# A change to a kernel

A Trainium2 kernel in Tile. Each change is traced through the code before it is run; then its result is given, and at the end why.

## The inputs

From the reference program:

~~~python
D_MODEL = 2048
BATCH = 1
SEQ = 256
DEPTH = 2
CHUNK = 64
EXPAND = 2
D_INNER = EXPAND * D_MODEL
HEAD_DIM = 128
N_HEADS = D_INNER // HEAD_DIM
N_LEFT_CHUNKS = 8
BAND = (N_LEFT_CHUNKS + 1) * CHUNK
REL_CLIP = 256
N_REL = 2 * REL_CLIP + 1
Q_BLOCK = 128
N_A_LAYERS = DEPTH // 2
N_B_LAYERS = DEPTH - N_A_LAYERS
EPS = 1e-6
NEG_INF = -1e30
N_META = 16
D_MIX = D_MODEL
CONV_W = D_MIX // 4
CONV_K = 31
HEAD_DIM_2 = 64
N_HEADS_2 = (D_MIX // 2) // HEAD_DIM_2
N_KV = 4
GROUP = N_HEADS_2 // N_KV
ATT_W = N_HEADS_2 * HEAD_DIM_2
KV_W = N_KV * HEAD_DIM_2
WINDOW = 128
BLOCK = 128
ROT_DIM = HEAD_DIM_2 // 4
ROPE_THETA = 500000.0
LRU_W = D_MIX // 4
LRU_HEADS = 8
LRU_HEAD_DIM = LRU_W // LRU_HEADS
LRU_CONV_K = 4
LRU_C = 8.0
IN_WIDTHS = (CONV_W, CONV_W, CONV_W,
             ATT_W, KV_W, KV_W, ATT_W,
             LRU_W, LRU_W)
IN_TOTAL = sum(IN_WIDTHS)
OUT_IN = CONV_W + ATT_W + LRU_W
LN_EPS = 1e-5
DEEPNORM_ALPHA = (2.0 * DEPTH) ** 0.25
NEG_INF_2 = -1e30
def setup_inputs(seed=0):
    out = dict(first_inputs(seed))
    for name, value in second_inputs(seed + 1).items():
        if name != "x":
            out[name + "_2"] = value
    return out
def setup_inputs(seed=0):
    import zlib
    import numpy as np
    out = dict(_drawn_inputs(seed))
    spreads = {}
    factors = {'a_norm': 8.0,
     'a_rel_bias': 8.0,
     'kv_norm': 8.0,
     'f_w': 2.912,
     'b_norm': 8.0,
     'final_norm': 2.888,
     'ln_in_g_2': 2.863,
     'conv_dw_b_2': 8.0,
     'conv_ln_g_2': 52.633,
     'conv_ln_b_2': 52.553,
     'conv_pw_b_2': 38.531,
     'attn_sinks_2': 48.367,
     'lru_conv_b_2': 8.0,
     'lru_ba_2': 200.0,
     'lru_bx_2': 64.0,
     'ln_in_b_2': 4.008}
    for name, (base, spread) in spreads.items():
        noise = np.random.default_rng([zlib.crc32(name.encode()), seed]).standard_normal(out[name].shape)
        drawn = base * np.exp(spread * noise) if base else spread * noise
        out[name] = __import__('jax').numpy.asarray(drawn.astype(out[name].dtype))
    for name, factor in factors.items():
        out[name] = (out[name] * factor).astype(out[name].dtype)
    return out
~~~

## The kernel

This version passes the check below. Parts that the changes do not touch are left out, as marked.

~~~python
import math
from contextlib import ExitStack
import numpy as np
import concourse.bass as bass
import concourse.tile as tile
from concourse import mybir
from concourse._compat import with_exitstack
F32 = mybir.dt.float32
F32R = mybir.dt.float32r
AF = mybir.ActivationFunctionType
ALU = mybir.AluOpType
AX = mybir.AxisListType
PSUM = bass.MemoryType.PSUM
DRAM = bass.MemoryType.DRAM
P = 128
S = 256
NM = 16
L = S + NM
LW = L + 2
HS = 8 * LW
NFIRST = 16
NI = 3
FIN = [(0, 2), (2, 4), (6, 2), (8, 4), (12, 2), (14, 2)]
# ... lines 24 to 30 stand in the diff
DI = 4096
NH = 32
SC_A = 128.0 ** -0.5
# ... lines 34 to 40 stand in the diff
_W = [("a_norm", 16), ("kv_norm", 16), ("b_norm", 16), ("final", 16), ("lng", 16), ("lnb", 16)]
for _l in range(2):
    _W += [(f"pg{_l}", 16), (f"pb{_l}", 16), (f"cw{_l}", 4 * N_CONV), (f"cb{_l}", 4), (f"clg{_l}", 4),
           (f"clb{_l}", 4), (f"pwb{_l}", 4), (f"rw{_l}", 16), (f"rb{_l}", 4), (f"ba{_l}", 4),
           (f"bx{_l}", 4), (f"lam{_l}", 4), (f"sink{_l}", 16), (f"sinkc{_l}", 4)]
COL = {}
_n = 0
for _k, _c in _W:
    COL[_k] = (_n, _c)
    _n += _c
NP_ = _n
class Estimate:
# ... lines 53 to 57 left out
    def box(ap):
# ... lines 59 to 61 left out
        lo = hi = f0
        for st, n in l[1:]:
            d = st * (n - 1)
            lo, hi = lo + min(d, 0), hi + max(d, 0)
        return ap.tensor.name, p0, p0 + l[0][1], lo, hi + 1
    def alloc(self, tag, bufs, t):
        r = self.ring.setdefault(tag, [])
        if len(r) >= bufs:
            self.base[t.tensor.name] = r[-bufs]
        r.append(t.tensor.name)
# ... lines 72 to 93 left out
    def cost(self, eng, op, out, ins, k):
# ... lines 95 to 111 left out
        if eng == "dve":
            two = sum(1 for i in ins if i.free_size() > 1) > 1
# ... lines 114 to 122 left out
class Lane:
    def __init__(self, est, eng, obj):
        self.est, self.eng, self.obj = est, eng, obj
    def __getattr__(self, op):
        fn = getattr(self.obj, op)
        def call(*a, **k):
# ... lines 129 to 133 left out
            est, e = self.est, self.eng
            est.start(e, ins, outs, est.cost(e, op, outs[0], ins, k))
            return fn(*a, **k)
        return call
class Pool:
    def __init__(self, est, pool, bufs=1):
        self.est, self.pool, self.bufs = est, pool, bufs
    def tile(self, shape, dtype, tag=None, name=None, **k):
        t = self.pool.tile(shape, dtype, **({"tag": tag} if tag else {}), name=name, **k)
        self.est.alloc((id(self), tag or name), k.get("bufs", self.bufs), t)
        return t
class Chunk:
    def __init__(self, mm, begin=None, evac=None, spawn=(), need=(), after=()):
        self.mm, self.begin, self.evac = mm, begin, evac
        self.spawn, self.need, self.after = spawn, need, after
class Prog:
    def __init__(self, nc, est, lanes, wstream, raw, hl):
        self.nc, self.est, self.ws, self.raw, self.hl = nc, est, wstream, raw, hl
        self.V, self.SA = lanes
        self.chunks, self.tasks, self.pending = [], [], []
        self.rawt, self.ht, self.loaded = {}, {}, 0
        self.ready, self.said, self.forced, self.later = {}, {}, False, []
    def add(self, c):
        self.chunks.append(c)
    def load(self, i):
        ci, h = divmod(i, 2)
        if ci >= len(self.chunks):
            return
        t = self.raw.tile([P, 1024], F32, tag="raw", name=f"raw{i}")
        self.nc.sync.dma_start(out=t, in_=self.ws[ci][:, 1024 * h:1024 * h + 1024])
        self.rawt[i] = t
    def ahead(self, i):
        while self.loaded <= i:
            self.load(self.loaded)
            self.loaded += 1
# ... lines 169 to 181 stand in the diff
    def spawn(self, g):
        self.tasks.append(g)
        self.ready[g] = self.est.done
        return g
    def advance(self, g):
        keep, self.est.done = self.est.done, 0.0
        said = next(g, "end")
        if self.est.done:
            self.ready[g] = self.est.done
        self.est.done = max(keep, self.est.done)
# ... lines 192 to 195 left out
    def step(self, force=False):
        clk = self.est.clk
        late = []
        for g in list(self.tasks):
            if self.said.get(g) == "fill":
                late.append(g)
# ... lines 202 to 212 left out
    def drain(self, names):
        n, named = 0, lambda: [g for g in self.tasks if g.gi_code.co_name in names]
        while named():
            e0 = dict(self.est.clk)
# ... lines 217 to 219 left out
            if e0 == self.est.clk:
# ... lines 221 to 223 left out
    def run(self):
        for i in range(LOOK + 1):
            self.prepare(i)
            self.high(i)
            if i < LOOK:
                self.low(i)
        for i in range(2 * len(self.chunks)):
            ci, h = divmod(i, 2)
            c = self.chunks[ci]
            self.high(i + LOOK + 1)
            self.low(i + LOOK)
            if h == 0:
                if c.need:
                    self.flush()
# ... lines 238 to 245 stand in the diff
                if c.evac:
                    self.pending.append(lambda c=c: (self.drain(c.after), c.evac()))
                for g in c.spawn:
                    self.pending.append(lambda g=g: self.spawn(g()))
        self.flush()
        self.forced = True
        while self.tasks:
            self.step(True)
    def flush(self):
        todo, self.pending, self.later = self.pending + self.later, [], []
        self.est.done = 0.0
        for e in todo:
            e()
@with_exitstack
def hybrid_kernel(ctx: ExitStack, tc: tile.TileContext, A: dict, stop=None, dump=None):
    nc = tc.nc
    ctx.enter_context(tc.manual_schedule())
# ... lines 263 to 269 stand in the diff
    pacc = ctx.enter_context(tc.tile_pool(name="pacc", bufs=3, space=PSUM))
    ps2 = scope.enter_context(tc.tile_pool(name="ps2", bufs=2, space=PSUM))
    ps1 = scope.enter_context(tc.tile_pool(name="ps1", bufs=1, space=PSUM))
    dram = ctx.enter_context(tc.tile_pool(name="dram", bufs=1, space=DRAM))
# ... lines 274 to 280 stand in the diff
        return [slot.tile([P, 8, LW], dt, tag=tag + c, name=name + c) for c in "ab"]
    def tk(b, kt, c0=0, c1=S):
        return b[kt // 8][:, kt % 8, c0:c1]
    X = new("s0", "X", F32)
    nc.sync.dma_start(out=pv, in_=A["pvec"])
    def x_load(k0):
        nc.sync.dma_start(out=X[k0 // 8][:, k0 % 8:k0 % 8 + 4, NM:L], in_=A["xT"][:, k0:k0 + 4])
    x_load(0)
# ... lines 289 to 292 left out
    V.memset(eps[:, 0:1], 1e-6)
    V.memset(eps[:, 1:2], 1e-5)
    SA.activation(out=ident[:, 0:1], in_=ones[:, 0:1], func=AF.Copy)
    fb = const.tile([32, 1], F32, name="fb")
    def late_consts():
        nc.sync.dma_start(out=ident, in_=A["ident"])
        nc.sync.dma_start(out=fb, in_=A["f_b"])
    def par(name, i, n=1):
# ... lines 301 to 350 stand in the diff
        to = ssum if to is None else to
        if first:
            SA.activation(out=to[:, c0:], in_=x, func=AF.Square)
            return
        t = com.tile([P, L], F32, tag="sq", name="sq", bufs=SQB)
        SA.activation(out=t[:, c0:], in_=x, func=AF.Square)
        V.tensor_tensor(out=to[:, c0:], in0=to[:, c0:], in1=t[:, c0:], op=ALU.add)
    def sq_acc2(x, first, c0, to):
        if first:
            SA.activation(out=to[:, c0:], in_=x, func=AF.Square)
            return lambda: None
        t = com.tile([P, L], F32, tag="sq", name="sq", bufs=SQB)
        SA.activation(out=t[:, c0:], in_=x, func=AF.Square)
        return lambda: V.tensor_tensor(out=to[:, c0:], in0=to[:, c0:], in1=t[:, c0:], op=ALU.add)
    rs_b = wk.tile([P, S], F32, tag="rs_b", name="rs_b")
    rs_c = wk.tile([P, 2], F32, tag="rs_c", name="rs_c")
    def rms_stats():
        ps = ps2.tile([P, 512], F32, tag="s", name="ps_st")
        TE.matmul(ps[:, :S], ones, ssum[:, NM:], start=True, stop=True)
        for t in range(2):
            TE.matmul(ps[:, S + t:S + t + 1], ssum[:, NM + 128 * t:NM + 128 * t + 128], ones[:, 0:1], start=True, stop=True)
        yield
        SA.activation(out=rs_b, in_=ps[:, :S], func=AF.Sqrt, scale=1.0 / DM, bias=eps[:, 0:1])
        SA.activation(out=rs_c, in_=ps[:, S:S + 2], func=AF.Sqrt, scale=1.0 / DM, bias=eps[:, 0:1])
        V.reciprocal(out=rs_b, in_=rs_b)
        V.reciprocal(out=rs_c, in_=rs_c)
    def gsplit(name, kt, x, h, lo):
# ... lines 378 to 384 stand in the diff
            for k0 in (4, 8, 12):
                x_load(k0)
                if k0 == 4:
                    prog.ahead(1)
# ... lines 389 to 395 stand in the diff
        part = [ssum[:, NM:], com.tile([P, L], F32, tag="sq", name="ssum1", bufs=SQB)[:, NM:]]
        for c in range(2):
            SA.activation(out=sq[c][:, :, NM:L], in_=X[c][:, :, NM:L], func=AF.Square)
            yield
            V.tensor_reduce(out=part[c], in_=sq[c][:, :, NM:L].rearrange("p k t -> p t k"), axis=AX.X, op=ALU.add)
        V.tensor_tensor(out=part[0], in0=part[0], in1=part[1], op=ALU.add)
# ... lines 402 to 426 stand in the diff
        TE.matmul(s[:, 0:128], q[:, i, 0:128], k[:, i, 0:128], start=True, stop=True)
        qs, ks = cur["qs"], cur["ks"]
        pair3(s[:, 128:384], qs[:, 0, i], qs[:, 1, i], ks[:, 0, i], ks[:, 1, i], True, True)
        return s
    def pair3(out, aH, aL, bH, bL, start, stop):
        TE.matmul(out, aH, bH, start=start, stop=False)
        TE.matmul(out, aH, bL, start=False, stop=False)
        TE.matmul(out, aL, bH, start=False, stop=stop)
    def split(key, x):
        t = cur[key] = wk.tile([P, 2] + list(x.shape[1:]), F32R, tag=key, name=key)
        SA.copy(out=t[:, 0], in_=x)
        return lambda: V.tensor_tensor(out=t[:, 1], in0=x, in1=t[:, 0].bitcast(F32), op=ALU.subtract)
    def softmax(s, add0, add1, op):
        e = wk.tile([P, 384], F32, tag="e", name="e", bufs=2)
        m = wk.tile([P, 6], F32, tag="m", name="m", bufs=4)
        V.tensor_tensor_reduce(out=e[:, 0:128], in0=s[:, 0:128], in1=add0, op0=op, op1=ALU.max, scale=1.0, scalar=-3.0e38, accum_out=m[:, 0:1])
        V.tensor_tensor_reduce(out=e[:, 128:384], in0=s[:, 128:384], in1=add1, op0=op, op1=ALU.max, scale=1.0, scalar=-3.0e38, accum_out=m[:, 1:2])
        V.tensor_scalar(out=m[:, 2:4], in0=m[:, 0:2], scalar1=-1.0, scalar2=None, op0=ALU.mult)
        SA.activation(out=e[:, 0:128], in_=e[:, 0:128], func=AF.Exp, bias=m[:, 2:3], scale=1.0, accum_out=m[:, 4:5])
        SA.activation(out=e[:, 128:384], in_=e[:, 128:384], func=AF.Exp, bias=m[:, 3:4], scale=1.0, accum_out=m[:, 5:6])
        V.reciprocal(out=m[:, 4:6], in_=m[:, 4:6])
        V.tensor_scalar(out=e[:, 0:128], in0=e[:, 0:128], scalar1=m[:, 4:5], scalar2=None, op0=ALU.mult)
        V.tensor_scalar(out=e[:, 128:384], in0=e[:, 128:384], scalar1=m[:, 5:6], scalar2=None, op0=ALU.mult)
        return e
    def transposes(e):
        t = ps1.tile([P, 512], F32, tag="t", name="t")
        for b in range(3):
            TE.transpose(t[:, 128 * b:128 * b + 128], e[:, 128 * b:128 * b + 128], ident)
        return t
    def pt_evac(t):
        pt = wk.tile([P, 128], F32, tag="pt", name="pt")
        h = split("pts", t[:, 0:256])
        SA.copy(out=pt, in_=t[:, 256:384])
        h()
        return pt
    def pv_mm(i, pt, v):
        o = ps2.tile([P, 512], F32, tag="o", name="o")
        d = slice(128 * i, 128 * i + 128)
        (v, vs), ps = v, cur["pts"]
# ... lines 466 to 468 left out
    def att_core(add, op):
        lo = [split("qs", cur["q"][:, :, 128:256]), split("ks", cur["k"])]
# ... lines 471 to 478 left out
        s1 = scores(1)
# ... lines 480 to 482 left out
        e1 = softmax(s1, *add[1], op)
        yield
        while "vnew" not in cur:
            yield
        v = cur.pop("vnew")
# ... lines 488 to 492 left out
        cur["o"] = o + [pv_mm(1, pt, v)]
    def bias_load(g):
        b = wk.tile([P, 2, S], F32, tag="bias", name="bias", bufs=2)
        t = A["rel"]
        src = bass.AP(tensor=t.tensor, offset=t.offset + 2 * g * 513 + 129, ap=[[1, P], [513, 2], [1, S]])
        nc.sync.dma_start(out=b, in_=src)
        GP.memset(b[0:64, :, 0:64], NEG)
        return b
    og = {}
    def att_a(g):
        def att_task():
            b = cur.pop("bias")
            if g + 1 < 16:
                cur["bias"] = bias_load(g + 1)
            yield from att_core([(b[:, i, 127::-1], b[:, i, 255::-1]) for i in range(2)], ALU.add)
        return att_task
    def gate_a(g):
        def gate_task():
            gt = cur["g"]
            SA.activation(out=gt, in_=gt, func=AF.Silu)
            yield
            while "o" not in cur:
                yield
# ... lines 516 to 528 stand in the diff
        mt = wk.tile([P, KT, NM], F32, tag="dec", name="mt", bufs=2)
        nc.sync.dma_start(out=mt, in_=A["meta"])
        for _ in range(4):
# ... lines 532 to 537 stand in the diff
        SA.activation(out=r[:, 0], in_=ps[:, 0:NM], func=AF.Copy, scale=1.0 / DM)
        V.tensor_tensor(out=mt, in0=mt, in1=r[:, 0:1].to_broadcast([P, KT, NM]), op=ALU.subtract)
        for c in range(2):
            SA.copy(out=X[c][:, :, 0:NM], in_=mt[:, 8 * c:8 * c + 8])
# ... lines 542 to 547 stand in the diff
        SA.activation(out=combm, in_=ps[:, 0:NM], func=AF.Sqrt, scale=1.0 / DM, bias=eps[:, 1:2])
        V.reciprocal(out=combm, in_=combm)
# ... lines 550 to 556 stand in the diff
        if g == 0:
            first = [c.evac for c in prog.chunks]
            for c in prog.chunks[:2]:
# ... lines 560 to 582 stand in the diff
        for i in range(2):
            fchunk(ogsrc, None, last=False, key=f"acc{i}")
        for i in range(2):
            fchunk(ogsrc, ev_x1(m + i), kt0=16, first=False, key=f"acc{i}", need=("gate_task", "att_task") if m + i == 0 else (),
                   spawn=[rms_stats] if m + i == 15 else [])
    if stop == "A":
        prog.run()
        for c in range(2):
# ... lines 591 to 607 stand in the diff
        V.tensor_scalar(out=z, in0=z, scalar1=fb, scalar2=None, op0=ALU.add)
        y = wk.tile([32, S], F32, tag="f1", name="fy")
        u = wk.tile([32, S], F32, tag="f2", name="fu")
        w = wk.tile([32, S], F32, tag="f3", name="fw")
        V.scalar_tensor_tensor(out=y, in0=z, scalar=-1.0, in1=z, op0=ALU.mult, op1=ALU.max)
        SA.activation(out=y, in_=y, func=AF.Exp, scale=-1.0)
        yield
        log1p(w, y, u)
        yield
        V.scalar_tensor_tensor(out=z, in0=z, scalar=0.0, in1=w, op0=ALU.min, op1=ALU.subtract)
        V.memset(u, 1.0)
        V.tensor_tensor_scan(out=y, data0=u, data1=z, initial=0.0, op0=ALU.mult, op1=ALU.add)
# ... lines 620 to 622 left out
        for j in range(2):
            TE.transpose(t[:, 32 * j:32 * j + 32], y[:, 128 * j:128 * j + 128], ident[0:32, 0:32])
        yield
        SA.copy(out=cumq.rearrange("p a b -> p (a b)"), in_=t[:, 0:64])
        cur["cb"] = cum_load(0)
    def log1p(out, y, u):
        V.tensor_scalar(out=u, in0=y, scalar1=1.0, scalar2=None, op0=ALU.add)
        SA.activation(out=out, in_=u, func=AF.Ln)
        V.scalar_tensor_tensor(out=y, in0=u, scalar=-1.0, in1=y, op0=ALU.add, op1=ALU.subtract)
        V.reciprocal(out=u, in_=u)
        V.tensor_tensor(out=y, in0=y, in1=u, op=ALU.mult)
        V.tensor_tensor(out=out, in0=out, in1=y, op=ALU.subtract)
    def cum_load(g):
        t = wk.tile([P, 2, S], F32, tag="bias", name="cb", bufs=2)
        nc.sync.dma_start(out=t, in_=cumd[2 * g:2 * g + 2, :].partition_broadcast(P))
        return t
    cmask = wk.tile([P, S], F32, tag="cmask", name="cmask")
    def att_b(g):
        def att_task():
            cb = cur.pop("cb")
            if g + 1 < 16:
                cur["cb"] = cum_load(g + 1)
            d = []
            for i in range(2):
                x = wk.tile([P, 384], F32, tag="dec", name="dec", bufs=2)
                c0, c1 = cumq[:, 0, 2 * g + i:2 * g + i + 1], cumq[:, 1, 2 * g + i:2 * g + i + 1]
                V.scalar_tensor_tensor(out=x[:, 0:128], in0=cb[:, i, 0:128], scalar=c0, in1=cmask[:, 128:], op0=ALU.subtract, op1=ALU.add)
                V.scalar_tensor_tensor(out=x[:, 128:], in0=cb[:, i], scalar=c1, in1=cmask, op0=ALU.subtract, op1=ALU.add)
                d.append(x)
            yield from att_core([(x[:, 0:128], x[:, 128:]) for x in d], ALU.subtract)
        return att_task
    ogf = {}
    ogb = {}
    def gate_b(g):
        def gate_task():
            gt = cur["g"]
            SA.activation(out=gt, in_=gt, func=AF.Silu)
            yield
            while "o" not in cur:
                yield
            o = cur.pop("o")
            if g % 8 == 0:
                ogf[g // 8] = new(("s5", "s6")[g // 8], "ogf", F32)
            for i in range(2):
                V.tensor_tensor(out=tk(ogf[g // 8], (2 * g + i) % 16), in0=o[i][:, :S], in1=gt[:, i], op=ALU.mult)
# ... lines 668 to 677 stand in the diff
        return og_task
# ... lines 679 to 699 stand in the diff
            yield
        return bank()
    def bank():
        t = banks.pop(banks.index(min(banks)))
        b = B2["ps"].tile([P, 512], F32, tag="g", name="bank")
        est.use[b.tensor.name] = [(0, P, 0, 512, t, True, "")]
        return b
    def take():
        while not banks:
            prog.force()
        return bank()
    def put(b):
        banks.append(est.last)
# ... lines 713 to 717 left out
    def open_block2():
        scope.close()
        B2["ps"] = ctx.enter_context(tc.tile_pool(name="psg", bufs=5, space=PSUM))
        w = Pool(est, ctx.enter_context(tc.tile_pool(name="wk2", bufs=1)))
        B2["wk"] = w
# ... lines 723 to 726 left out
        B2["mm"] = tb[0:64, 2 * L + 544:2 * L + 560]
        B2["sx2"] = w.tile([P, L], F32, tag="agt", name="sx2", bufs=4)
# ... lines 729 to 734 left out
    def boundary(gname, bname, c0, first, move, slots=None, last=False):
# ... lines 736 to 744 left out
        def fin(m):
# ... lines 746 to 750 left out
            if move:
                y, h, lo, g = tk(X, m, 0, L), tk(B2["hH"], m, 0, L), tk(B2["hL"], m, 0, L), par(gname, m)
# ... lines 753 to 770 left out
        def post(m):
# ... lines 772 to 774 left out
            if m == 0 and move:
                B2["hH"], B2["hL"] = new(slots[0], "dH"), new(slots[1], "dL")
                for c in range(2):
                    for j, nm in ((L, gname), (L + 1, bname)):
                        p = par(nm, 8 * c, 8).unsqueeze(2)
                        h, lo = B2["hH"][c][:, :, j:j + 1], B2["hL"][c][:, :, j:j + 1]
# ... lines 781 to 808 left out
    def ln_stats(c0, first):
        def ln_task():
# ... lines 811 to 816 left out
            if first:
                b3 = yield from get()
                TE.matmul(b3[:, :n], ones, B2["sx2"][:, c0:], start=True, stop=True)
# ... lines 820 to 823 left out
            SA.activation(out=b, in_=b2[:, :n], func=AF.Copy, scale=1.0 / DM)
            V.tensor_tensor(out=c, in0=b, in1=b, op=ALU.mult)
            V.scalar_tensor_tensor(out=c, in0=b1[:, :n], scalar=1.0 / DM, in1=c, op0=ALU.mult, op1=ALU.subtract)
            V.tensor_scalar(out=c, in0=c, scalar1=0.0, scalar2=None, op0=ALU.max)
            if first:
                r = shift[:, c0:]
                SA.activation(out=r, in_=b3[:, :n], func=AF.Sqrt, scale=1.0 / DM, bias=eps[:, 0:1])
# ... lines 831 to 833 left out
            SA.activation(out=c, in_=c, func=AF.Sqrt, scale=1.0, bias=eps[:, 1:2])
            V.reciprocal(out=c, in_=c)
            if first:
# ... lines 837 to 845 left out
    def resid(m, ab, gsc, bsc, c0):
        x = tk(X, m, c0, L)
        V.tensor_tensor(out=x, in0=x, in1=ab[0][:, c0:], op=ALU.mult)
        V.tensor_tensor(out=x, in0=x, in1=ab[1][:, c0:], op=ALU.add)
        SA.activation(out=x, in_=x, func=AF.Identity, scale=gsc, bias=bsc)
    def ev_x2(m):
        post = post_in
        def f(acc):
# ... lines 854 to 860 stand in the diff
    for m in range(0, 16, 2):
        for i in range(2):
            fchunk(ogbsrc, None, last=False, key=f"acc{i}")
        for i in range(2):
            fchunk(ogbsrc, ev_x2(m + i), kt0=16, first=False, key=f"acc{i}", need=("att_task", "gate_task", "og_task") if m + i == 0 else (),
                   spawn=[ln_stats(NM, True)] if m + i == 15 else [])
    if stop == "B":
        prog.run()
        return
    def hsrc(c0):
        return lambda kt: (tk(B2["hH"], kt, c0, LW), tk(B2["hL"], kt, c0, LW))
    def carve(ap, off, n, w=L):
        return ap[:, off:off + n * w].rearrange("p (t n) -> p t n", n=w)
    def layer(l):
        cq = 0 if l == 0 else NM
        nq = L - cq
        T = {}
        F = {}
        def flag(f):
            F[f] = est.done
        def wait(*fs):
            while not all(f in F and (prog.forced or F[f] <= est.clk["pe"]) for f in fs):
                yield
        gin, bin_ = (("lng", "lnb") if l == 0 else ("pg0", "pb0"))
        sd, sn = (("s5", "s6"), ("s2", "s3")) if l == 0 else (("s2", "s3"), ("s5", "s6"))
        def ev(c0, dst, func=AF.Identity, then=None):
            n = L - c0
            def f(acc):
                comb, nb = T["ab"]
                w2 = B2["wk"].tile([P, 2], F32, tag="w2", name="w2", bufs=3)
                t = B2["wk"].tile([P, L], F32, tag="evt", name="evt", bufs=2)
                V.tensor_tensor(out=t[:, c0:], in0=acc[:, :n], in1=comb[:, c0:], op=ALU.mult)
                V.tensor_copy(out=w2, in_=acc[:, n:n + 2])
                V.scalar_tensor_tensor(out=t[:, c0:], in0=nb[:, c0:], scalar=w2[:, 0:1], in1=t[:, c0:], op0=ALU.mult, op1=ALU.add)
                SA.activation(out=dst(), in_=t[:, c0:], func=func, bias=w2[:, 1:2], scale=1.0)
                if then:
                    then()
            return f
        def ev1(c0, dst, func=AF.Identity, then=None):
            def f(acc):
                SA.activation(out=dst(), in_=acc[:, :L - c0], func=func)
                if then:
                    then()
            return f
        def half(tag, name):
            return slot.tile([P, HS], F32, tag=tag, name=name)
# ... lines 907 to 932 left out
        def norm_task():
            comb, nb = T["ab"]
            late = None
            for m in range(16):
                x, g, b = tk(X, m, 0, L), par(gin, m), par(bin_, m)
                h, lo = tk(T["hH"], m, 0, L), tk(T["hL"], m, 0, L)
# ... lines 939 to 951 left out
                def f():
                    V.tensor_tensor(out=T["cpad"][:, i, 30:], in0=cv, in1=sg, op=ALU.mult)
                    flag(("c", i))
# ... lines 955 to 962 left out
        def conv_task():
# ... lines 964 to 974 left out
            y, q2 = T["cacc"][:, :, :nq], T["cpad"][:, :, :nq]
            sm = B2["wk"].tile([P, L], F32, tag="csm", name="csm")[:, :nq]
            V.tensor_reduce(out=sm, in_=y.rearrange("p i t -> p t i"), axis=AX.X, op=ALU.add)
            yield
            b = yield from get()
            TE.matmul(b[:, :nq], ones, sm, start=True, stop=True)
            yield
            SA.activation(out=sm, in_=b[:, :nq], func=AF.Copy, scale=1.0 / 512)
            put(b)
            yield
            V.tensor_tensor(out=y, in0=y, in1=wide(sm, 4), op=ALU.subtract)
            SA.activation(out=q2, in_=y, func=AF.Square)
            yield
            V.tensor_reduce(out=sm, in_=q2.rearrange("p i t -> p t i"), axis=AX.X, op=ALU.add)
            yield
            b = yield from get()
            TE.matmul(b[:, :nq], ones, sm, start=True, stop=True)
            yield
            SA.activation(out=sm, in_=b[:, :nq], func=AF.Sqrt, scale=1.0 / 512, bias=eps[:, 1:2])
# ... lines 994 to 998 left out
            for i in range(4):
                SA.activation(out=y[:, i], in_=y[:, i], func=AF.Silu, scale=par(f"clg{l}", i), bias=par(f"clb{l}", i))
            yield
            ca = slot.tile([P, 8, LW], F32R, tag="s1b", name="ca")
            h, lo = T["caH"], T["caL"] = ca[:, 0:4], ca[:, 4:8]
            SA.copy(out=h[:, :, :nq], in_=y)
            yield
            V.tensor_tensor(out=lo[:, :, :nq], in0=y, in1=h[:, :, :nq].bitcast(F32), op=ALU.subtract)
# ... lines 1007 to 1018 stand in the diff
                    y = T["cg"][:, i, cq:]
                    V.scalar_tensor_tensor(out=y, in0=a[:, :nq], scalar=par(f"pwb{l}", i), in1=y, op0=ALU.add, op1=ALU.mult)
                    put(a)
            prog.pending.append(e)
        def rot(x, c0, name):
            def rot_task():
                b = yield from get()
                TE.matmul(b[:, :L - c0], B2["R"], x[:, c0:], start=True, stop=True)
                yield
                t = B2["wk"].tile([P, L], F32, tag="rt", name="rt", bufs=2)[:, c0:]
# ... lines 1029 to 1034 left out
        def v_task():
            for j in range(2):
                vp = B2["vpad"]
                vf = T["vf"][:, j]
                SA.copy(out=vp[:, :, 0:NM], in_=vf[:, 0:NM].unsqueeze(1).to_broadcast([P, 4, NM]))
# ... lines 1040 to 1042 left out
                TE.transpose(t[:, 0:128], vf[:, NM:NM + 128], ident)
                TE.transpose(t[:, 128:256], vf[:, NM + 128:L], ident)
                TE.transpose(t[:, 256:384], vp.rearrange("p a b -> p (a b)"), ident)
                yield
                f = slice(128 * j, 128 * j + 128)
                SA.copy(out=T["vt"][:, :, f], in_=t[:, 0:256].rearrange("p (a b) -> p a b", a=2))
                for h in range(4):
                    r = slice(32 * h, 32 * h + 32)
                    SA.copy(out=B2["vm"][r, h, f], in_=t[r, 256:384])
# ... lines 1052 to 1150 left out
        def meta_queries(p):
# ... lines 1152 to 1166 left out
            for b in range(2):
                V.tensor_tensor_reduce(out=e[:, b], in0=bks[b][0:64, 0:NM], in1=B2["mm"], op0=ALU.add, op1=ALU.max,
                                       scale=SC_2, scalar=sk[:, b:b + 1], accum_out=z[:, 0, b:b + 1])
# ... lines 1170 to 1200 left out
            z = B2["wk"].tile([P, 5, 4], F32, tag="cl", name="cl")
# ... lines 1202 to 1260 left out
        def hsplit(src, dst, kt0, n=4):
            h, lo = (T[d][:, kt0:kt0 + n, :nq] if len(src.shape) == 3 else T[d][:, kt0, :nq] for d in dst)
# ... lines 1263 to 1302 left out
        def pchunk(c0, dst, func=AF.Identity, then=None, **kw):
            k = len(prog.chunks) - first_chunk
            if k < NFIRST:
                fchunk(hsrc(c0), ev(c0, dst, func, then), n=LW - c0, **kw)
            else:
                kw["need"] = ("norm_task",) if k == NFIRST else ()
                fchunk(hs if c0 == 0 else hq, ev1(c0, dst, func, then), n=L - c0, **kw)
                if k == NFIRST:
                    c = prog.chunks[-1]
                    bg = c.begin
                    c.begin = lambda: (bg(), begin_scratch())
        for i in range(4):
            pchunk(0, cv_dst, after=("ln_task",) if i == 0 else (), spawn=[norm_task, lru_prep_task, conv_task] if i == 0 else [])
            pchunk(0, sg_dst, AF.Sigmoid, glu(i))
        b0 = prog.chunks[first_chunk]
        ev0 = b0.evac
        b0.evac = lambda: (begin_layer(), ev0())
        for j in range(2):
            pchunk(0, lambda j=j: T["k"][:, j], spawn=[lambda j=j: rot(T["k"][:, j], 0, ("k", j))()])
        for j in range(2):
            pchunk(0, lambda j=j: T["vf"][:, j], spawn=[v_task] if j == 1 else [])
        for t in range(8):
            pchunk(cq, lambda t=t: T["q"][:, t, cq:],
                   spawn=[lambda t=t: rot(T["q"][:, t], cq, ("q", t))()] + ([att(t // 4)] if t % 4 == 3 else []))
        for i in range(4):
            pchunk(0, lambda i=i: T["rpad"][:, i, 3:], then=mark(("rx", i)), spawn=[lru_task] if i == 0 else [])
# ... lines 1329 to 1332 left out
        for t in range(8):
            pchunk(cq, lambda t=t: ag_dst(t), AF.Silu, then=mark(("ag", t)), spawn=[mix_lo, mix_hi] if t == 0 else [])
        post = boundary(f"pg{l}", f"pb{l}", cq, False, l == 0, ("s2", "s3"), l == 1)
        def ev_o(m):
            def f(acc):
                x = tk(X, m, cq, L)
                V.scalar_tensor_tensor(out=x, in0=x, scalar=ALPHA, in1=acc[:, :nq], op0=ALU.mult, op1=ALU.add)
                post(m)
            return f
        def msrc(kt):
# ... lines 1343 to 1355 stand in the diff
                for m in (m0, m0 + 1):
                    ev_o(m)(two[m])
                    if m > 2:
                        put(two[m])
            return f
        for i in range(NI):
            if i == NI - 1:
                prog.add(Chunk(pw_mm, need=("conv_task",), evac=lambda: flag("pw")))
            prog.add(Chunk(two_mm(2 * i, 0), need=("mix_lo",) if i == 0 else ()))
        for i in range(NI):
            prog.add(Chunk(two_mm(2 * i, 1), need=("mix_hi",) if i == 0 else (), evac=two_ev(2 * i)))
        for m in range(2 * NI, 16):
            fchunk(msrc, ev_o(m), n=nq, spawn=[ln_stats(cq, False)] if m == 15 and l == 0 else [])
    layer(0)
    layer(1)
    prog.run()
    b1, b2 = bank(), bank()
    for b, u, w in ((b2, sumd[:, NM:], tk(X, 15, NM, L)), (b1, ssum[:, NM:], B2["sq15"][:, NM:])):
        TE.matmul(b[:, :S], ones, u, start=True, stop=False)
        TE.matmul(b[:, :S], ones, w, start=False, stop=True)
    mean, c = (com.tile([P, L], F32, tag=t, name=t)[:, NM:] for t in ("nb", "comb"))
    SA.activation(out=mean, in_=b2[:, :S], func=AF.Copy, scale=1.0 / DM)
    SA.activation(out=c, in_=b2[:, :S], func=AF.Square, scale=1.0 / DM)
    Y = [X[m // 8][:, m % 8:m % 8 + n, NM:L] for m, n in FIN]
    def sub(i):
        V.tensor_tensor(out=Y[i], in0=Y[i], in1=wide(mean, FIN[i][1]), op=ALU.subtract)
    sub(0)
    V.scalar_tensor_tensor(out=c, in0=b1[:, :S], scalar=1.0 / DM, in1=c, op0=ALU.mult, op1=ALU.subtract)
    V.tensor_scalar(out=c, in0=c, scalar1=0.0, scalar2=None, op0=ALU.max)
    SA.activation(out=c, in_=c, func=AF.Sqrt, scale=1.0, bias=eps[:, 1:2])
    sub(1)
    V.reciprocal(out=c, in_=c)
    for i, (m0, n) in enumerate(FIN):
        V.tensor_tensor(out=Y[i], in0=Y[i], in1=wide(c, n), op=ALU.mult)
# ... lines 1390 to 1425 left out
def pack(w, k0, c0, nk=16, nc_=128):
# ... lines 1427 to 1433 left out
        for part in (0, 1):
# ... lines 1435 to 1452 left out
        for part in (0, 1):
# ... lines 1454 to 1501 left out
        for n, src in (("pg", "ln_post_g"), ("pb", "ln_post_b"), ("cb", "conv_dw_b"), ("clg", "conv_ln_g"),
                       ("clb", "conv_ln_b"), ("pwb", "conv_pw_b"), ("rb", "lru_conv_b"), ("ba", "lru_ba"),
                       ("bx", "lru_bx"), ("lam", "lru_lambda")):
# ... lines 1505 to 1532 left out
~~~

## The check

Each version is built for the chip and then run in the instruction-level simulator with its race detector on. The run must end, and the outputs must be finite and agree with the reference within bounds. A version can fail by a data race, a semaphore race, a deadlock, NaN or inf, wrong values, a read of memory that it has not written, or a refusal by the build. The simulator fills memory that was never written with NaN and refuses most reads of bytes that still belong to an earlier tile. Tile gives a tile its slot at its first write; tiles of one tag take their slots in the order in which the code first writes them, while other ready work may be reordered; a deadlock over slots is found when the kernel is built.

## Change 1, to the kernel above

~~~diff
--- before.py
+++ after.py
@@ -24,7 +24,7 @@
 TAB = 2 * L + 128 + 416 + 16
 FILL = 2500.0
 MID = 4
-SQB = 3
+SQB = 2
 BACK = 4000.0
 KT = 16
 DM = 2048
@@ -34,7 +34,7 @@
 SC_2 = 64.0 ** -0.5
 NEG = -1.0e30
 LOOK = 3
-RAWB = 5
+RAWB = 4
 ALPHA = 4.0 ** 0.25
 N_CONV = 31
 BACC = {"dynamic_dma_scratch_size": 1024}
@@ -169,13 +169,12 @@
     def high(self, i):
         if i < 2 * len(self.chunks):
             self.ahead(i)
-            self.ht[i] = [self.hl.tile([P, 1024], F32R, tag="wh", name=f"wh{i}", bufs=LOOK + 2)]
-            self.SA.copy(out=self.ht[i][0], in_=self.rawt[i])
+            self.ht[i] = self.hl.tile([P, 2, 1024], F32R, tag="w", name=f"w{i}")
+            self.SA.copy(out=self.ht[i][:, 0], in_=self.rawt[i])
     def low(self, i):
         if i < 2 * len(self.chunks):
-            Lo = self.hl.tile([P, 1024], F32R, tag="wl", name=f"wl{i}", bufs=LOOK + 1)
-            self.V.tensor_tensor(out=Lo, in0=self.rawt.pop(i), in1=self.ht[i][0].bitcast(F32), op=ALU.subtract)
-            self.ht[i].append(Lo)
+            t = self.ht[i]
+            self.V.tensor_tensor(out=t[:, 1], in0=self.rawt.pop(i), in1=t[:, 0].bitcast(F32), op=ALU.subtract)
             self.ahead(i + RAWB)
     def defer(self, f):
         self.later.append(f)
@@ -238,8 +237,7 @@
                     self.drain(c.need)
                 if c.begin:
                     c.begin()
-            H, Lo = self.ht.pop(i)
-            c.mm(h, H, Lo)
+            c.mm(h, self.ht.pop(i))
             self.flush()
             self.step()
             if h == 1:
@@ -263,7 +261,7 @@
     const = ctx.enter_context(tc.tile_pool(name="const", bufs=1))
     slot = ctx.enter_context(tc.tile_pool(name="slot", bufs=1))
     rawp = ctx.enter_context(tc.tile_pool(name="rawp", bufs=RAWB))
-    hlp = ctx.enter_context(tc.tile_pool(name="hlp", bufs=LOOK + 1))
+    hlp = ctx.enter_context(tc.tile_pool(name="hlp", bufs=LOOK + 2))
     com = ctx.enter_context(tc.tile_pool(name="com", bufs=1))
     scope = ctx.enter_context(ExitStack())
     wk = scope.enter_context(tc.tile_pool(name="wk", bufs=1))
@@ -274,7 +272,7 @@
     est = Estimate()
     V, SA, TE, GP = (Lane(est, e, o) for e, o in (("dve", nc.vector), ("act", nc.scalar), ("pe", nc.tensor), ("pool", nc.gpsimd)))
     const, slot, com, wk, ps1 = (Pool(est, p) for p in (const, slot, com, wk, ps1))
-    hlp, pacc, ps2 = Pool(est, hlp, LOOK + 1), Pool(est, pacc, 3), Pool(est, ps2, 2)
+    hlp, pacc, ps2 = Pool(est, hlp, LOOK + 2), Pool(est, pacc, 3), Pool(est, ps2, 2)
     prog = Prog(nc, est, (V, SA), A["wstream"], rawp, hlp)
     pv = const.tile([P, NP_], F32, name="pv")
     def new(tag, name, dt=F32R):
@@ -301,50 +299,62 @@
         c = COL[name][0] + i
         return pv[:, c:c + n]
     st = {}
-    def mm3(acc, H, Lo, j, mH, mL, first, last):
-        w = slice(128 * j, 128 * j + 128)
+    def mm3(acc, wt, j, mH, mL, first, last):
+        H, Lo, w = wt[:, 0], wt[:, 1], slice(128 * j, 128 * j + 128)
         TE.matmul(acc, H[:, w], mH, start=first, stop=False)
         TE.matmul(acc, H[:, w], mL, start=False, stop=False)
         TE.matmul(acc, Lo[:, w], mH, start=False, stop=last)
-    def fchunk(src, evac, n=S, c0=0, kt0=0, first=True, last=True, key="acc", tiles=16, **kw):
+    def mm2(acc, wt, j, both, mH, first, last):
+        w = slice(128 * j, 128 * j + 128)
+        two = [lambda: TE.matmul(acc[:, 0:512], wt[:, 0, w], both, start=first, stop=last),
+               lambda: TE.matmul(acc[:, 256:512], wt[:, 1, w], mH, start=False, stop=False)]
+        for f in two if first else two[::-1]:
+            f()
+    def fchunk(src, evac, n=None, kt0=0, first=True, last=True, key="acc", **kw):
         def begin():
             if first:
                 st[key] = pacc.tile([P, 512], F32, tag="acc", name="acc")
-        def mm(h, H, Lo):
-            a = st[key][:, :n]
+        def mm(h, wt):
             for j in range(8):
                 kt = kt0 + 8 * h + j
-                mH, mL = src(kt)
-                mm3(a, H, Lo, j, mH, mL, first and h == 0 and j == 0, last and h == 1 and j == 7)
+                f, l = first and h == 0 and j == 0, last and h == 1 and j == 7
+                if n is None:
+                    mm2(st[key], wt, j, *src(kt), f, l)
+                else:
+                    mm3(st[key][:, :n], wt, j, *src(kt), f, l)
                 if j < 7 and j % MID == MID - 1:
                     prog.step()
         def ev():
             evac(st_acc.pop())
         st_acc = []
-        def mm_(h, H, Lo):
-            mm(h, H, Lo)
+        def mm_(h, wt):
+            mm(h, wt)
             if h == 1 and last:
                 st_acc.append(st[key])
         prog.add(Chunk(mm_, begin, ev if last else None, **kw))
-    def pair(tH, tL, c0, n):
-        return lambda kt: (tk(tH, kt, c0, c0 + n), tk(tL, kt, c0, c0 + n))
-    def vchunk(half, tH, tL, evac, **kw):
+    def new4(tags, name):
+        return [slot.tile([P, 4, 2, LW], F32R, tag=t + c, name=name + t + c) for t in tags for c in "ab"]
+    def part(b, kt, i, n=1):
+        t = b[kt // 4]
+        return t[:, kt % 4, i, :S] if n == 1 else t[:, kt % 4:kt % 4 + n, i, :S]
+    def moving(b):
+        return lambda kt: (b[kt // 4][:, kt % 4, :, :S], part(b, kt, 0))
+    def vchunk(half, b, evac, **kw):
         def begin():
             if half == 0:
                 st["v0"] = pacc.tile([P, 512], F32, tag="acc", name="accv0")
                 st["v1"] = pacc.tile([P, 512], F32, tag="acc", name="accv1")
-        def mm(h, H, Lo):
+        def mm(h, wt):
             for j in range(4):
                 kt = 8 * half + 4 * h + j
                 w = slice(256 * j, 256 * j + 256)
                 f, l = kt == 0, kt == 15
                 for t in range(2):
-                    a = st[f"v{t}"][:, :256]
-                    sH = tk(tH, kt, 128 * t, 128 * t + 128)
-                    sL = tk(tL, kt, 128 * t, 128 * t + 128)
-                    TE.matmul(a, sH, H[:, w], start=f, stop=False)
-                    TE.matmul(a, sH, Lo[:, w], start=False, stop=False)
-                    TE.matmul(a, sL, H[:, w], start=False, stop=l)
+                    a, k = st[f"v{t}"], slice(128 * t, 128 * t + 128)
+                    two = [lambda: TE.matmul(a, part(b, kt, 0)[:, k], wt[:, :, w], start=f, stop=l),
+                           lambda: TE.matmul(a[:, 256:512], part(b, kt, 1)[:, k], wt[:, 0, w], start=False, stop=False)]
+                    for x in two if f else two[::-1]:
+                        x()
         prog.add(Chunk(mm, begin, (lambda: evac(st["v0"], st["v1"])) if half == 1 else None, **kw))
     ssum = com.tile([P, L], F32, tag="ssum", name="ssum")
     def sq_acc(x, first, c0=NM, to=None):
@@ -378,7 +388,7 @@
         g = par(name, kt)
         SA.activation(out=h, in_=x, func=AF.Copy, scale=g)
         V.scalar_tensor_tensor(out=lo, in0=x, scalar=g, in1=h.bitcast(F32), op0=ALU.mult, op1=ALU.subtract)
-    hA = new("s1", "hAH"), new("s2", "hAL")
+    hA = new4(("s1", "s2"), "hA")
     def prepare(i):
         if i == 0:
             prog.ahead(0)
@@ -389,7 +399,7 @@
             prog.ahead(2)
             late_consts()
         for kt in range(*((0, 4), (4, 8), (8, 16))[i]) if i < 3 else ():
-            gsplit("a_norm", kt, tk(X, kt, NM, L), tk(hA[0], kt), tk(hA[1], kt))
+            gsplit("a_norm", kt, tk(X, kt, NM, L), part(hA, kt, 0), part(hA, kt, 1))
     prog.prepare = prepare
     def first_stats():
         sq = new("s3", "xsq", F32)
@@ -402,25 +412,35 @@
         yield
         yield from rms_stats()
     cur = {}
+    def both(acc, p=P):
+        t = wk.tile([P, S], F32, tag="evb", name="evb")[:p]
+        V.tensor_copy(out=t, in_=acc[:p, S:])
+        V.tensor_tensor(out=t, in0=acc[:p, :S], in1=t, op=ALU.add)
+        return t
     def evq(i, scale):
         def f(acc):
             if i == 0:
                 cur["q"] = wk.tile([P, 2, S], F32, tag="q", name="q")
-            V.scalar_tensor_tensor(out=cur["q"][:, i], in0=acc[:, :S], scalar=scale, in1=rs_b, op0=ALU.mult, op1=ALU.mult)
+            V.scalar_tensor_tensor(out=cur["q"][:, i], in0=both(acc), scalar=scale, in1=rs_b, op0=ALU.mult, op1=ALU.mult)
         return f
     def evk(i, key):
         def f(acc):
             if i == 0:
                 cur[key] = wk.tile([P, 2, S], F32, tag=key, name=key)
-            V.tensor_tensor(out=cur[key][:, i], in0=acc[:, :S], in1=rs_b, op=ALU.mult)
+            V.tensor_tensor(out=cur[key][:, i], in0=both(acc), in1=rs_b, op=ALU.mult)
         return f
-    def evv(a0, a1):
-        cur["v"] = wk.tile([P, 2, S], F32, tag="v", name="v")
-        SA.activation(out=cur["v"][:, 0], in_=a0[:, :S], func=AF.Copy, scale=rs_c[:, 0:1])
-        SA.activation(out=cur["v"][:, 1], in_=a1[:, :S], func=AF.Copy, scale=rs_c[:, 1:2])
-        lo = split("vs", cur["v"][:, 0])
-        cur["vnew"] = cur["v"], cur["vs"]
-        prog.defer(lo)
+    def evv(*acc):
+        v = cur["v"] = wk.tile([P, 2, S], F32, tag="v", name="v")
+        for t in range(2):
+            SA.activation(out=v[:, t], in_=acc[t][:, :S], func=AF.Copy, scale=rs_c[:, t:t + 1])
+        def rest():
+            for t in range(2):
+                V.scalar_tensor_tensor(out=v[:, t], in0=acc[t][:, S:], scalar=rs_c[:, t:t + 1], in1=v[:, t], op0=ALU.mult, op1=ALU.add)
+            def high():
+                lo = split("vs", v[:, 0])
+                prog.defer(lambda vs=cur["vs"]: (lo(), cur.update(vnew=(v, vs))))
+            prog.defer(high)
+        prog.defer(rest)
     def scores(i):
         q, k = cur["q"], cur["k"]
         s = ps2.tile([P, 512], F32, tag="s", name="s")
@@ -516,13 +536,13 @@
             o = cur.pop("o")
             if g % 8 == 0:
                 i = g // 8
-                og[i] = (new("s3" if i == 0 else "s5", f"ogH{i}"), new("s4" if i == 0 else "s6", f"ogL{i}"))
-            H, Lo = og[g // 8]
+                og[i] = new4((("s3", "s4"), ("s5", "s6"))[i], f"og{i}")
             for i in range(2):
                 kt = (2 * g + i) % 16
                 V.tensor_tensor(out=gt[:, i], in0=o[i][:, :S], in1=gt[:, i], op=ALU.mult)
-                SA.copy(out=tk(H, kt), in_=gt[:, i])
-                V.tensor_tensor(out=tk(Lo, kt), in0=gt[:, i], in1=tk(H, kt).bitcast(F32), op=ALU.subtract)
+                H = part(og[g // 8], kt, 0)
+                SA.copy(out=H, in_=gt[:, i])
+                V.tensor_tensor(out=part(og[g // 8], kt, 1), in0=gt[:, i], in1=H.bitcast(F32), op=ALU.subtract)
         return gate_task
     combm = com.tile([P, NM], F32, tag="combm", name="combm")
     def meta_task():
@@ -532,6 +552,7 @@
             yield
         r = wk.tile([P, 2, NM], F32, tag="mr", name="mr")
         V.tensor_reduce(out=r[:, 0], in_=mt.rearrange("p k t -> p t k"), axis=AX.X, op=ALU.add)
+        yield
         ps = ps1.tile([P, 512], F32, tag="t", name="ps_m")
         TE.matmul(ps[:, 0:NM], ones, r[:, 0], start=True, stop=True)
         yield
@@ -542,6 +563,7 @@
         SA.activation(out=mt, in_=mt, func=AF.Square)
         yield
         V.tensor_reduce(out=r[:, 1], in_=mt.rearrange("p k t -> p t k"), axis=AX.X, op=ALU.add)
+        yield
         ps = ps1.tile([P, 512], F32, tag="t", name="ps_m2")
         TE.matmul(ps[:, 0:NM], ones, r[:, 1], start=True, stop=True)
         yield
@@ -550,7 +572,7 @@
     cur["bias"] = bias_load(0)
     st["fs"] = prog.spawn(first_stats())
     for g in range(16):
-        mv = pair(hA[0], hA[1], 0, S)
+        mv = moving(hA)
         fchunk(mv, evq(0, SC_A))
         fchunk(mv, evq(1, SC_A))
         fchunk(mv, evk(0, "k"))
@@ -560,23 +582,23 @@
                 c.evac, c.begin = None, lambda: st.update(acc=ps2.tile([P, 512], F32, tag="o", name="acc0"))
             prog.chunks[2].evac, prog.chunks[2].after = (lambda: [e() for e in first]), ("first_stats",)
         fchunk(mv, evk(1, "k"), spawn=[att_a(g)] + ([meta_task] if g == 1 else []))
-        vchunk(0, hA[0], hA[1], evv)
-        vchunk(1, hA[0], hA[1], evv)
+        vchunk(0, hA, evv)
+        vchunk(1, hA, evv)
         fchunk(mv, evk(0, "g"))
         fchunk(mv, evk(1, "g"), spawn=[gate_a(g)])
     def ogsrc(kt):
-        H, Lo = og[kt // 16]
-        return tk(H, kt % 16), tk(Lo, kt % 16)
-    hkv = [], []
-    hb = [], []
+        return moving(og[kt // 16])(kt % 16)
+    hkv, hb = [], []
+    def add_to(x, acc):
+        for a in (acc[:, :S], acc[:, S:]):
+            V.tensor_tensor(out=x, in0=a, in1=x, op=ALU.add)
     def ev_x1(m):
         def f(acc):
             x = tk(X, m, NM, L)
-            V.tensor_tensor(out=x, in0=acc[:, :S], in1=x, op=ALU.add)
+            add_to(x, acc)
             if m == 0:
-                hkv[0].extend(new("s1", "hkvH"))
-                hkv[1].extend(new("s2", "hkvL"))
-            gsplit("kv_norm", m, x, tk(hkv[0], m), tk(hkv[1], m))
+                hkv.extend(new4(("s1", "s2"), "hkv"))
+            gsplit("kv_norm", m, x, part(hkv, m, 0), part(hkv, m, 1))
             sq_acc(x, m == 0)
         return f
     for m in range(0, 16, 2):
@@ -591,17 +613,16 @@
             nc.sync.dma_start(out=dump[:, 8 * c:8 * c + 8], in_=X[c][:, :, NM:L])
         return
     def hb_task():
-        hb[0].extend(new("s3", "hbH"))
-        hb[1].extend(new("s4", "hbL"))
+        hb.extend(new4(("s3", "s4"), "hb"))
         for kt in range(KT):
-            gsplit("b_norm", kt, tk(X, kt, NM, L), tk(hb[0], kt), tk(hb[1], kt))
+            gsplit("b_norm", kt, tk(X, kt, NM, L), part(hb, kt, 0), part(hb, kt, 1))
             if kt % 2:
                 yield
     cumd = dram.tile([NH, S], F32, name="cumd")
     cumq = wk.tile([P, 2, NH], F32, tag="cumq", name="cumq")
     def ev_f(acc):
         z = wk.tile([32, S], F32, tag="f0", name="fz")
-        V.tensor_tensor(out=z, in0=acc[0:32, :S], in1=rs_b[0:32], op=ALU.mult)
+        V.tensor_tensor(out=z, in0=both(acc, 32), in1=rs_b[0:32], op=ALU.mult)
         cur["z"] = z
     def f_task():
         z = cur.pop("z")
@@ -668,10 +689,9 @@
         return gate_task
     def og_split(b):
         def og_task():
-            H, Lo = new(("s1", "s3")[b], "ogbH"), new(("s2", "s4")[b], "ogbL")
-            ogb[b] = H, Lo
+            ogb[b] = new4((("s1", "s2"), ("s3", "s4"))[b], f"ogb{b}")
             for kt in range(0, KT, 2):
-                x, h, lo = (t[kt // 8][:, kt % 8:kt % 8 + 2, :S] for t in (ogf[b], H, Lo))
+                x, h, lo = ogf[b][kt // 8][:, kt % 8:kt % 8 + 2, :S], part(ogb[b], kt, 0, 2), part(ogb[b], kt, 1, 2)
                 SA.copy(out=h, in_=x)
                 V.tensor_tensor(out=lo, in0=x, in1=h.bitcast(F32), op=ALU.subtract)
                 yield
@@ -679,21 +699,19 @@
     def cm_load():
         nc.sync.dma_start(out=cmask, in_=A["cmask"])
         yield
-    kvsrc = lambda kt: (tk(hkv[0], kt), tk(hkv[1], kt))
-    bsrc = lambda kt: (tk(hb[0], kt), tk(hb[1], kt))
+    kvsrc, bsrc = moving(hkv), moving(hb)
     fchunk(kvsrc, ev_f, after=("rms_stats",), spawn=[f_task, cm_load, hb_task])
     for g in range(16):
         fchunk(kvsrc, evk(0, "k"))
         fchunk(kvsrc, evk(1, "k"))
-        vchunk(0, hkv[0], hkv[1], evv)
-        vchunk(1, hkv[0], hkv[1], evv, spawn=[og_split(0)] if g == 15 else [])
+        vchunk(0, hkv, evv)
+        vchunk(1, hkv, evv, spawn=[og_split(0)] if g == 15 else [])
         fchunk(bsrc, evq(0, SC_A), need=("f_task", "hb_task", "cm_load") if g == 0 else ())
         fchunk(bsrc, evq(1, SC_A), spawn=[att_b(g)])
         fchunk(bsrc, evk(0, "g"))
         fchunk(bsrc, evk(1, "g"), spawn=[gate_b(g)] + ([og_split(1)] if g == 15 else []))
     def ogbsrc(kt):
-        H, Lo = ogb[kt // 16]
-        return tk(H, kt % 16), tk(Lo, kt % 16)
+        return moving(ogb[kt // 16])(kt % 16)
     banks = [0.0] * 5
     def get():
         while not (banks and (prog.forced or min(banks) <= est.clk["pe"])):
@@ -854,7 +872,7 @@
             if m == 0:
                 open_block2()
             x = tk(X, m, NM, L)
-            V.tensor_tensor(out=x, in0=acc[:, :S], in1=x, op=ALU.add)
+            add_to(x, acc)
             post(m)
         return f
     post_in = boundary("lng", "lnb", NM, True, True, ("s5", "s6"))
@@ -1007,12 +1025,12 @@
             flag("conv")
         def silu_cg():
             SA.activation(out=T["cg"][:, :, cq:], in_=T["cg"][:, :, cq:], func=AF.Silu)
-        def pw_mm(h, H, Lo):
+        def pw_mm(h, wt):
             acc = []
             for mo in range(2):
                 a = take()
                 for kt in range(4):
-                    mm3(a[:, :nq], H, Lo, 4 * mo + kt, T["caH"][:, kt, :nq], T["caL"][:, kt, :nq], kt == 0, kt == 3)
+                    mm3(a[:, :nq], wt, 4 * mo + kt, T["caH"][:, kt, :nq], T["caL"][:, kt, :nq], kt == 0, kt == 3)
                 acc.append((2 * h + mo, a))
             def e():
                 for i, a in acc:
@@ -1343,13 +1361,13 @@
             return T["H%d" % (kt // 8)][:, kt % 8, :nq], T["L%d" % (kt // 8)][:, kt % 8, :nq]
         two = {}
         def two_mm(m0, hh):
-            def mm(h, H, Lo):
+            def mm(h, wt):
                 m = m0 + h
                 if hh == 0:
                     two[m] = pacc.tile([P, 512], F32, tag="acc", name="acct") if m < 3 else take()
                 for j in range(8):
                     mH, mL = msrc(8 * hh + j)
-                    mm3(two[m][:, :nq], H, Lo, j, mH, mL, hh == 0 and j == 0, hh == 1 and j == 7)
+                    mm3(two[m][:, :nq], wt, j, mH, mL, hh == 0 and j == 0, hh == 1 and j == 7)
             return mm
         def two_ev(m0):
             def f():
~~~

### Trace

1. Hunks in order.
- Constants: `SQB` 3→2 (tag `sq`), `RAWB` 5→4 (tag `raw`).
- `high`/`low`: tags `wh` (5 × 4 KiB) and `wl` (4 × 4 KiB) become one tag `w`, `[P, 2, 1024]`. `run` passes one tile to `c.mm`. Pool `hlp` gets `LOOK + 2` bufs.
- `mm3` takes `wt`; new `mm2`; `fchunk` takes `mm2` when `n is None`; `pair` becomes `new4`, `part`, `moving`; `vchunk` writes 512 columns.
- `hA`, `og`, `hkv`, `hb`, `ogb` become four tiles `[P, 4, 2, LW]` on tags s1 to s4 and s5/s6.
- New `both` (tag `evb` in `wk`) and `add_to`; `evv` is deferred in stages.
- `meta_task` gains two yields.
- `ev_f`, `ev_x2`, `pw_mm` and `two_mm` adapt.

2. Space, per partition. `w`: 5 × 8192 = 40960 against 36864, +4096. `raw`: one 4096 buffer fewer. `sq`: one buffer of 272 × 4 = 1088 fewer. `evb`: 256 × 4 = 1024 more. Net: 4096 − 4096 − 1088 + 1024 = −64 bytes. A slot tile is 4·2·274 = 2192 words, equal to 8·274. After `scope.close()` the net is −1088. No PSUM pool grows. Space closes.

3. Raw ring with 4 buffers. `prepare` calls reach `ahead(2)`; `low(0)` pops raw0 and calls `ahead(4)`, which loads raw3 and raw4, raw4 in raw0's slot after its last read. `low(1)` loads raw5, `low(2)` raw6, `high(3)` reads raw3. In `run`, i=0: `high(4)` reads raw4, `low(3)` frees raw3 and loads raw7. A middle i: `high(i+4)` finds raw i+4 already loaded by `low(i)`. At the end `load` returns when `ci >= len(self.chunks)`. Every reuse follows the pop of the tile that had the slot.

4. Weight ring with 5 buffers. At trip i, `high(i+4)` first writes w(i+4) in the slot of w(i−1). The last reader of w(i−1) is `c.mm` of trip i−1, already written. At i=0, w4 takes the fifth slot. `t[:, 1]` of w(i+3) is written by `low(i+3)` at trip i, three trips before its `mm`; w0 to w2 get theirs in the opening loop. Does any matmul read an unwritten half? No: `low` always precedes the `pop`.

5. `mm2` arithmetic. `both` is `b[kt // 4][:, kt % 4, :, :S]`, `[P, 2, 256]`, so `acc[:, 0:512]` gets H·mH in 0:256 and H·mL in 256:512; the second matmul adds Lo·mH to 256:512. The moving operand is 512 wide and the output 512 fp32, one bank; the Trainium skill's tensor-engine page gives 128×512 as the moving limit. Steps of 274 and 1 words lie inside a partition.
Bits: the very first matmul has `start=f` over all 512 columns and comes first; its zero region is the whole bank, as the PSUM page of the Trainium skill states, and no other group shares that bank. The second, `start=False`, then adds. Later trips use `two[::-1]`: the half matmul, then the wide one. The last trip ends on the wide one with `stop=last`. For `kt0=16`, `first=False`, all sixteen trips use the reversed order on an already open group. Sum of the two halves equals the old three products.

6. `vchunk`. `a` is `[P, 512]`; stationary `part(b, kt, 0)[:, k]` is `[P, 128]`; moving `wt[:, :, w]` is `[P, 2, 256]`: sH·H and sH·Lo. Then sL·H goes to 256:512. `f` at kt=0 opens each of `v0`, `v1`, in two banks; kt=15 ends wide. The lambdas are called in the same iteration, so closure over `t` is harmless.

7. Indices. `new4(("s1","s2"))` yields s1a, s1b, s2a, s2b, each four kt: 16 in all. `part(..., 2)` in `og_task` has even kt, so kt%4 is 0 or 2 and stays in the tile. `moving(hkv)` keeps the list object that `hkv.extend` fills later. The name `part` in `first_stats` is a local list and that generator does not call the function. `mm2`'s parameter `both` is local too. Printed callers that pass `n` (`hsrc`, `hs`/`hq`, `msrc`) supply (mH, mL) pairs for `mm3`; those that omit it use `moving`. These close.

8. Slot tags. `hkv` reuses hA's s1/s2 at `ev_x1(0)`, after every group-A matmul is written. `hb` reuses og[0]'s s3/s4 in `hb_task`, spawned after the m loop. `ogb[0]` reuses hkv's slots, spawned after the last `vchunk` of g=15; `ogb[1]` reuses hb's after the last `bsrc` chunk. `og0` follows `xsq` on s3, whose `first_stats` is drained in chunk 2's `after`. No tile is displaced while a later matmul still needs it.

9. Deferred `evv`. Block A: the evac runs in the flush after g0's first half (ACT writes `v`), `rest` after g0's second half, `high` after g1's first half, `lo` and `vnew` after g1's second. Question: does a new accumulator take v0's bank before `rest` reads it? Ring of 3: v0, v1, g0, then g1 takes v0's bank; g1's first matmul is written after `rest`. Block B is the same with q0, q1. `flush` swaps `self.later` for `[]` before running, so each stage lands one flush later.
Can a drain wait for a `vnew` that only a later flush makes? `need` with `att_task` is met after two more chunks following g=15, when `vnew` is set; block B's g=0 `need` lists no `att_task`. The binding `vs=cur["vs"]` holds this group's tile. Closes.

10. Operands. `both`: `tensor_copy` PSUM→SBUF, then one PSUM and one SBUF input; `evq`/`evk` then read SBUF only, start partition 0 throughout. `add_to` and `rest` each have a single PSUM input. `ev_f` takes `[:32]`, matching `rs_b[0:32]`. All PSUM writes come from matmuls in fp32.

11. `meta_task` yields: only the allocation of `ps_m` is moved after a yield. Between its matmul and its read another task may transpose into tag `t`; the PE then waits for an ACT read that needs the earlier matmul and, under `manual_schedule`, the ACT instructions written before it. No cycle follows from the printed lines.

12. `SQB = 2`. `sq_acc` writes and adds at once. `first_stats` holds `ssum1`, ended before `ev_x1`. `sq_acc2` returns its add; how many are outstanding in `boundary` stands in left-out lines. With two buffers a third square waits for the first add, which itself needs the first square, the accumulator `to` and, under `manual_schedule`, the VectorE instructions written before it. No printed line makes that add wait for the third.

13. `og_split(1)` reads ogf kt 14 and 15, written by `gate_b(15)`, which is spawned just ahead of it. The `ogf` write and read of that pair and their spawn order are untouched apart from estimated timing; the stepping lines are left out, so a small risk remains over task order.

14. Weighing: no fault follows from the printed lines. Riskiest new access is the 512-column group with its half-bank addition, closed by `for f in two if first else two[::-1]` and `start=first` on the wide matmul. The bank reuse after `rest` is closed by flush order. Residual risks are the unseen `sq_acc2` depth and task timing. The forecast is that the version passes.

Verdict before the run: it passes the check (chance of passing: 79 in 100).

### Result

The version passed the check.

## Why change 1 passed

A near version read memory that it had not written, or went out of bounds:

~~~text
RuntimeError: Attempt to read data for sbuf tensor vs_592 (id: 88) accessed memory that's uninitialized
~~~

From that version to this one:

~~~diff
--- before.py
+++ after.py
@@ -439,6 +439,5 @@
             def high():
                 lo = split("vs", v[:, 0])
-                cur["vnew"] = v, cur["vs"]
-                prog.defer(lo)
+                prog.defer(lambda vs=cur["vs"]: (lo(), cur.update(vnew=(v, vs))))
             prog.defer(high)
         prog.defer(rest)
~~~

The easiest place to break is the hand-over of the value tile. `split("vs", v[:, 0])` writes only `t[:, 0]`; the low half `t[:, 1]` waits in the returned `lo`. The attention task polls `while "vnew" not in cur` and then takes `v = cur.pop("vnew")`.

The near version ran `cur["vnew"] = v, cur["vs"]` in `high` and only deferred `lo`. `flush` empties `self.later` before it runs the list, so `lo` ran one flush later. In between come `self.step()` and the steps inside `mm`, where a waiting task could write its reads ahead of `lo`. The message names `vs_592` as uninitialized; that the reader is the task's value matmul is likely, since it names no instruction and part of `pv_mm` is left out.

Here `(lo(), cur.update(vnew=(v, vs)))` writes the low half first, then publishes. Rule, from the code and the message: Tile orders a read only after writes already written in the program.

The kernel before the change also published before `lo`. There, in block A, `vnew` appeared in the flush after the first half of `evk(0, "g")`, against the first half of `evk(1, "g")` in the near version, two flushes later. Likely the task had not yet reached its wait; that timing is not printed.

On a chip. No chip run of this version is shown, and a pass in the simulator leaves that open.

The trace in hindsight. The pass was reached with the deciding risk only half examined. Step 9 counts the stages rightly: `evv`, `rest`, `high`, then "lo and vnew after g1's second". It asks about bank reuse and a drain, but not whether a task could see `vnew` before `lo`. Step 14 ranks the 512-column group as riskiest; the near run points to the hand-over instead. No conclusion of a step is false, but two are stated too broadly. Step 11 says that only the allocation of `ps_m` moves after a yield; the matmul that first writes it moves too, and so do the allocation and matmul of `ps_m2`. Step 9 says that block B is the same; at its g=0 the `need` of the first query chunk adds a flush, so the stages land earlier there. The recount agrees: 40960 against 36864 bytes for `w`, a net of −64, and −1088 after the scope closes. Steps 12 and 13 rested partly on left-out lines; the pass settles the depth of `sq_acc2` and the task timing for this schedule.

To carry over. When a change splits an evacuation into deferred stages, check that the key a polling task waits for is set after the last write to every tile it hands over, because a step between two flushes can write the reader first.
